# A change to a kernel

A Trainium2 kernel in raw Bass for eight cores. Each change is traced through the code before it is run; then its result is given, and at the end why.

## The inputs

From the reference program:

~~~python
D_MODEL = 1024
BATCH = 1
SEQ = 1024
DEPTH = 1
HEAD_DIM = 64
N_Q_HEADS = 8
N_KV_HEADS = 2
Q_PER_KV = N_Q_HEADS // N_KV_HEADS
ATTN_WIDTH = N_Q_HEADS * HEAD_DIM
KV_WIDTH = N_KV_HEADS * HEAD_DIM
WINDOW = 128
BLOCK = 128
ROPE_THETA = 500000.0
ROT_DIM = HEAD_DIM // 4
POOL_WINDOWS = (2, 4, 8, 16)
N_POOL_GROUPS = len(POOL_WINDOWS)
POOL_WIDTH = D_MODEL - ATTN_WIDTH
POOL_GROUP_WIDTH = POOL_WIDTH // N_POOL_GROUPS
MIX_WIDTH = ATTN_WIDTH + POOL_WIDTH
IN_PROJ_WIDTH = ATTN_WIDTH + 2 * KV_WIDTH + POOL_WIDTH
D_FF = 2816
FFN_RESIDUAL_WEIGHT = 0.5
LN_EPS = 1e-5
DEEPNORM_ALPHA = (2.0 * DEPTH) ** 0.25
DEEPNORM_BETA = (8.0 * DEPTH) ** -0.25
N_SUBLAYERS = 3
ADA_WIDTH = 3 * N_SUBLAYERS * D_MODEL
NEG_INF = -1e30
kernel_name = "hymba_swa_sink_multiscale_pool_macaron_deepnorm_adaln"
_drawn_inputs = setup_inputs
def setup_inputs(seed: int = 0) -> dict:
    key = jax.random.key(seed)
    ks = jax.random.split(key, 24)
    L, D = DEPTH, D_MODEL
    def nrm(k, shape, scale):
        return jax.random.normal(k, shape, jnp.float32) * scale
    v_cols = jnp.ones((IN_PROJ_WIDTH,), jnp.float32).at[
        ATTN_WIDTH + KV_WIDTH:ATTN_WIDTH + 2 * KV_WIDTH].set(DEEPNORM_BETA)
    return {
        "x": nrm(ks[0], (BATCH, SEQ, D), 1.0),
        "c": nrm(ks[1], (BATCH, D), 1.0),
        "w_ada": nrm(ks[2], (L, D, ADA_WIDTH), 0.1 * D ** -0.5),
        "b_ada": nrm(ks[3], (L, ADA_WIDTH), 0.01),
        "ffn1_w1": nrm(ks[4], (L, D, D_FF), D ** -0.5),
        "ffn1_w3": nrm(ks[5], (L, D, D_FF), D ** -0.5),
        "ffn1_w2": nrm(ks[6], (L, D_FF, D), DEEPNORM_BETA * D_FF ** -0.5),
        "ln1_g": 1.0 + nrm(ks[7], (L, D), 0.05),
        "ln1_b": nrm(ks[8], (L, D), 0.05),
        "w_in": nrm(ks[9], (L, D, IN_PROJ_WIDTH), D ** -0.5) * v_cols,
        "b_in": nrm(ks[10], (L, IN_PROJ_WIDTH), 0.01),
        "attn_sinks": nrm(ks[11], (L, N_Q_HEADS), 0.5),
        "w_pool": nrm(ks[12], (L, N_POOL_GROUPS, POOL_GROUP_WIDTH, POOL_GROUP_WIDTH), POOL_GROUP_WIDTH ** -0.5),
        "pool_scale": 1.0 + nrm(ks[13], (L, POOL_WIDTH), 0.1),
        "w_out": nrm(ks[14], (L, MIX_WIDTH, D), DEEPNORM_BETA * MIX_WIDTH ** -0.5),
        "b_out": nrm(ks[15], (L, D), 0.01),
        "ln2_g": 1.0 + nrm(ks[16], (L, D), 0.05),
        "ln2_b": nrm(ks[17], (L, D), 0.05),
        "ffn2_w1": nrm(ks[18], (L, D, D_FF), D ** -0.5),
        "ffn2_w3": nrm(ks[19], (L, D, D_FF), D ** -0.5),
        "ffn2_w2": nrm(ks[20], (L, D_FF, D), DEEPNORM_BETA * D_FF ** -0.5),
        "ln3_g": 1.0 + nrm(ks[21], (L, D), 0.05),
        "ln3_b": nrm(ks[22], (L, D), 0.05),
    }
def setup_inputs(seed=0):
    import zlib
    import numpy as np
    out = dict(_drawn_inputs(seed))
    spreads = {}
    factors = {'b_ada': 8.0, 'b_in': 21.408, 'attn_sinks': 30.059, 'b_out': 7.036}
    for name, (base, spread) in spreads.items():
        noise = np.random.default_rng([zlib.crc32(name.encode()), seed]).standard_normal(out[name].shape)
        drawn = base * np.exp(spread * noise) if base else spread * noise
        out[name] = __import__('jax').numpy.asarray(drawn.astype(out[name].dtype))
    for name, factor in factors.items():
        out[name] = (out[name] * factor).astype(out[name].dtype)
    return out
~~~

## The kernel

This version passes the check below. Parts that the changes do not touch are left out, as marked.

~~~python
import concourse.bass as bass
from concourse import mybir
from contextlib import ExitStack
NCORES = 8
P = 128
D = 1024
S = 1024
KC = D // P
H = 512
FF = 2816
BLOCKS = FF // (2 * P)
HEAD = 64
# ... lines 13 to 18 left out
PREV, OWN = 0, 1
ZA, ZB, ZC = BLOCKS, BLOCKS + 1, BLOCKS + 2
G0 = BLOCKS + 3
PANELS = G0 + BLOCKS
Z_COLS = {ZA: (0, 512), ZB: (512, 512), ZC: (1024, 256)}
Z_K, Z_V, Z_Q = 0, 128, 512
Z_POOL = (256, 384, 1024, 1152)
Z_PREV_W = 768
# ... lines 27 to 63 stand in the diff
PLACE = {what: n for n, what in enumerate(STREAM)}
QUARTERED = 6
V_BADA, V_G1, V_B1, V_G2, V_B2, V_BOUT, V_PS = 0, 72, 80, 88, 96, 104, 112
NV = 116
T_ID, T_OWN, T_OWN_T, T_PREV_T, T_ROPE, T_FLAG, T_NEG = 0, 128, 256, 384, 512, 576, 577
NT = 578
U1, U2P, U2O, U3 = 0, 8, 12, 16
def above(eng, sem, n):
    if n > 0:
        eng.wait_ge(sem, n)
def layer(nc, t, o_out):
# ... lines 75 to 77 left out
    def at(name, shape, dtype, offset=None):
# ... lines 79 to 84 left out
        return nc.alloc_sbuf_tensor_at(name, shape, dtype, offset=offset)
# ... lines 86 to 91 left out
    u_hi = at("u_hi", [P, 2, KC, P], f32r)
    u_lo = at("u_lo", [P, 2, KC, P], f32r)
    h = [at(f"h{i}", [P, D], f32) for i in range(2)]
    tmp = at("tmp", [P, D], f32)
# ... lines 96 to 100 left out
    gated = at("gated", [P, 2, 2 * P], f32)
    gt_hi = [at(f"gt_hi{i}", [P, 2, P], f32r) for i in range(2)]
    gt_lo = [at(f"gt_lo{i}", [P, 2, P], f32r) for i in range(2)]
    tables = at("tables", [P, NT], f32)
    vec = at("vec", [P, NV], f32)
    ones = at("ones", [P, P], f32)
    mods = at("mods", [P, 9 * KC], f32)
    coef = at("coef", [P, 3, 2, KC], f32)
# ... lines 109 to 135 left out
    ident = tables[:, T_ID:T_ID + P]
    z = (z_prev, z_own)
    ctx = ExitStack()
    with ctx:
        ps = ctx.enter_context(nc.psum_tensor("ps", [P, 8, H], f32))
        def sem(name):
            return ctx.enter_context(nc.semaphore(name))
        raw_in = [[sem(f"raw_in{s}_{q}") for q in range(GROUPS)] for s in range(RAW)]
        w2_in = [sem(f"w2_in{s}") for s in range(2)]
        vec_in, c_in, tables_in, x_in, sinks_in, mix_in = (sem(n) for n in ("vec_in", "c_in", "tables_in", "x_in", "sinks_in", "mix_in"))
        ones_ok, c_ok, warm_ok, c_spread = sem("ones_ok"), sem("c_ok"), sem("warm_ok"), sem("c_spread")
        high_ok, low_ok = sem("high_ok"), sem("low_ok")
        w2h_ok, w2l_ok = sem("w2h_ok"), sem("w2l_ok")
        ada_sum, mod_ok, coef_ok = sem("ada_sum"), sem("mod_ok"), sem("coef_ok")
        spread_done, gate_ok = sem("spread_done"), sem("gate_ok")
        x_t, u32_ok, uh_ok, u_ready = sem("x_t"), sem("u32_ok"), sem("uh_ok"), sem("u_ready")
        up_done, silu_ok, g_ok, t_done, gh_ok, gl_ok, down_done = (sem(n) for n in (
            "up_done", "silu_ok", "g_ok", "t_done", "gh_ok", "gl_ok", "down_done"))
# ... lines 154 to 157 left out
        diff_done, diff_ok, pool_done, pooled_ok = (sem(n) for n in ("diff_done", "diff_ok", "pool_done", "pooled_ok"))
        sink_ok, sc_done, prev_ok, sel_ok, max_ok, neg_ok, sd_ok, exp_ok, den_ok, rec_ok, prob_ok = (sem(n) for n in (
            "sink_ok", "sc_done", "prev_ok", "sel_ok", "max_ok", "neg_ok", "sd_ok", "exp_ok", "den_ok", "rec_ok", "prob_ok"))
        pt_done, pt_ok, pv_done, attn_ok, turned_ok = (sem(n) for n in ("pt_done", "pt_ok", "pv_done", "attn_ok", "turned_ok"))
# ... lines 162 to 167 stand in the diff
        def part_of(cols, bank):
            return ps[:, bank, 0:cols.stop - cols.start]
        NORM_BANKS = ((0, 1), (6, 7), (6, 7), (6, 7))
        RES_BANKS = {1: (6, 7), 2: (0, 1)}
        def step(e):
            if e < E2:
                return 0, GATINGS[e][0], GATINGS[e][1], GATINGS[e][0]
            return 1, e - E2, OWN, G0 + e - E2
        def panel_used(w):
            if w < BLOCKS:
                return up_done, GATINGS.index((w, OWN)) + 1
            if w < G0:
                return z_done, {ZA: 2, ZB: 3, ZC: 5}[w]
            return up_done, E2 + w - G0 + 1
# ... lines 182 to 185 left out
        def w2_used(v):
            return down_through(GATINGS.index((v, OWN)) if v < BLOCKS else E2 + v - BLOCKS)
        def used(n):
            kind, x = STREAM[n]
            return {"w": panel_used(x), "wo": (part_done, PARTS_BEFORE[2] + 1 + 2 * x), "ada": (ada_sum, GROUPS * (x + 1))}[kind]
        def landed(eng, n, q):
            if n < QUARTERED:
                eng.wait_ge(raw_in[n % RAW][q], 16 * (n // RAW + 1))
            else:
                eng.wait_ge(raw_in[n % RAW][0], 16 * (n // RAW + 1))
        def width(w):
            return Z_COLS[w][1] if w in Z_COLS else H
# ... lines 198 to 211 stand in the diff
                dst = raw[n % RAW]
                if kind == "ada":
                    dst, src = piece[n % RAW], t["ada"][x]
                elif kind == "wo":
                    src = t["w_out"][x]
                elif x < BLOCKS:
                    src = t["up"][0, x]
                elif x < G0:
                    src = t["w_in"][:, :, Z_COLS[x][0]:Z_COLS[x][0] + Z_COLS[x][1]]
                    dst = dst[:, :, 0:width(x)]
# ... lines 222 to 229 stand in the diff
                    sp.dma_start(dst[:, :, :], src).then_inc(raw_in[n % RAW][0], 16)
            def load_w2(v):
                if v == BLOCKS:
                    sp.wait_ge(pv_done, 2)
                elif v >= 2 and v != BLOCKS + 1:
# ... lines 235 to 250 stand in the diff
            sp.wait_ge(stored, 32)
        @block.gpsimd
        def _(pool):
            pool.memset(ones[:, :], 1.0).then_inc(ones_ok, 1)
            pool.memset(half_pow, -0.5).then_inc(ones_ok, 1)
            def rows(dst, name, landed):
                pool.dma_start(dst, t[name].broadcast_to([P, t[name].shape[1]])).then_inc(landed, 16)
            pool.wait_ge(ada_sum, EARLY * GROUPS)
            rows(sinks[:, 0:NH], "sinks", sinks_in)
# ... lines 260 to 264 left out
            rows(b_in[:, :], "b_in", mix_in)
# ... lines 266 to 270 left out
            rows(g3_row, "ln3_g", last_in)
            rows(b3_row, "ln3_b", last_in)
            power(3)
        @block.tensor
        def _(pe):
            def panel_product(out, w, tile, k0, k1, base=None, per=2, first=False, last=KC - 1):
# ... lines 277 to 283 stand in the diff
                    pe.matmul(out, x_h, high[hs][:, k, 0:n], start=(k == 0), stop=False)
                    pe.matmul(out, x_h, low[ls][:, k, 0:n], start=False, stop=False)
# ... lines 286 to 296 stand in the diff
                    return mm
            def gated_transposes(e):
                pe.wait_ge(g_ok, e + 1)
                if e >= 2:
                    pe.wait_ge(gl_ok, e - 1)
# ... lines 302 to 308 stand in the diff
                v = BLOCKS * f + i
                s, last = v % 2, i == BLOCKS - 1
                pe.wait_ge(gl_ok, e + 1)
                pe.wait_ge(w2l_ok, 2 * v + 2)
                for cols, at_bank in PARTS[tile if f == 0 else 3]:
                    out = part_of(cols, at_bank)
                    for j in range(2):
                        pe.matmul(out, gt_hi[e % 2][:, j], w2_hi[s][:, j, cols], start=(i == 0 and j == 0), stop=False)
                        pe.matmul(out, gt_hi[e % 2][:, j], w2_lo[s][:, j, cols], start=False, stop=False)
                        mm = pe.matmul(out, gt_lo[e % 2][:, j], w2_hi[s][:, j, cols], start=False, stop=(last and j == 1))
                    if last:
                        mm.then_inc(part_done, 1)
                if not last:
                    mm.then_inc(down_done, 1)
            def spread(g, half, out):
                unit = GATES[g]
                pe.wait_ge(mod_ok, 2 * (pieces_of(unit) - 1 + half))
                for c in range(KC // 2):
                    k = unit * KC + KC // 2 * half + c
                    mm = pe.transpose(ps[:, out, c * P:(c + 1) * P], mods[:, k:k + 1].broadcast_to([P, P]), ident)
                mm.then_inc(spread_done, 1)
            def norm_transposes(l, tile):
                for k in range(KC):
                    if k % 4 == 0:
                        pe.wait_ge(n_ok, 2 * l + k // 4 + 1)
                    mm = pe.transpose(ps[:, NORM_BANKS[l][k // 4], k % 4 * P:(k % 4 + 1) * P], h[tile][:, k * P:(k + 1) * P], ident)
                    if k % 4 == 3:
                        mm.then_inc(nt_done, 1)
            def residual_transposes(l):
                for half in range(2):
                    pe.wait_ge(turned_ok, 8 * (l - 1) + 4 * half + 4)
                    for c in range(4):
                        mm = pe.transpose(ps[:, RES_BANKS[l][half], c * P:(c + 1) * P], turned[:, 4 * half + c], ident)
                    mm.then_inc(res_t, 1)
            pe.wait_ge(ones_ok, 2)
            pe.wait_ge(c_in, 16)
            for half in range(2):
                mm = pe.matmul(ps[:, TR + half], ones[0:1, :], c_one[:, half * H:(half + 1) * H], start=True, stop=True)
            mm.then_inc(c_spread, 1)
            pe.wait_ge(tables_in, 16)
            pe.wait_ge(x_in, 32)
            for k in range(KC):
                for tile in range(2):
                    n = k % 2 * 2 + tile
                    mm = pe.transpose(ps[:, k // 2, n * P:(n + 1) * P], h[tile][:, k * P:(k + 1) * P], ident)
# ... lines 354 to 373 stand in the diff
            down(E2 - 1)
            pe.wait_ge(g_ok, E2)
            def project(w, tile, out, k0=0, k1=KC, base=None):
                mm = panel_product(ps[:, out, 0:width(w)], w, tile, k0, k1, base, first=tile == PREV or w == ZB)
                if k1 == KC:
                    mm.then_inc(z_done, 1)
            project(ZA, PREV, 4, 0, 6, U2P)
            pe.wait_ge(gl_ok, E2)
            norm_transposes(1, OWN)
            project(ZA, PREV, 4, 6, KC, U2P)
            project(ZA, OWN, 0, base=U2O)
            project(ZB, OWN, 1, 0, 4)
            pe.wait_ge(rope_ok, 2)
            for tile in range(2):
                mm = pe.transpose(ps[:, 2, tile * P:(tile + 1) * P], z[tile][:, Z_K:Z_K + P], ident)
            mm.then_inc(kt_done, 1)
# ... lines 390 to 393 left out
            for c in range(PER_KV):
                mm = pe.transpose(ps[:, 3, c * P:(c + 1) * P], z_own[:, Z_Q + c * P:Z_Q + (c + 1) * P], ident)
            mm.then_inc(qt_done, 1)
            pe.wait_ge(z_ok, 1)
            project(ZC, OWN, 4)
            def out_product(part, ks, first, last):
# ... lines 400 to 403 left out
                for k in ks:
                    mm = pe.matmul(out, mixed[:, k], raw[n % RAW][:, k, cols.start - j * H:cols.stop - j * H],
                                   start=(first and k == ks[0]), stop=(last and k == ks[-1]))
                return mm
            def scores(kv):
                rows = slice(kv * HEAD, (kv + 1) * HEAD)
                above(pe, sel_ok, kv)
                for c in range(PER_KV):
                    mm = pe.matmul(ps[:, c // 2, c % 2 * 2 * P:(c % 2 + 1) * 2 * P], q_t[rows, c],
                                   k_t[rows].rearrange("p t n -> p (t n)"), start=True, stop=True)
                mm.then_inc(sc_done, 1)
            def prob_transposes(kv):
                pe.wait_ge(prob_ok, kv + 1)
                for c in range(PER_KV):
                    mm = pe.transpose(ps[:, TR + kv, c * P:(c + 1) * P], probs[:, kv, c], ident)
                mm.then_inc(pt_done, 1)
            def values(kv):
                rows = slice(kv * HEAD, (kv + 1) * HEAD)
                pe.wait_ge(pt_ok, 2 * kv + 2)
                for tile in (OWN, PREV):
                    v = z[tile][:, Z_V + kv * HEAD:Z_V + (kv + 1) * HEAD]
                    mm = pe.matmul(ps[rows, 2], v, pt[:, tile].rearrange("p c n -> p (c n)"), start=(tile == OWN), stop=(tile == PREV))
                mm.then_inc(pv_done, 1)
# ... lines 427 to 434 left out
            for g in range(4):
                for tile in range(2):
                    mm = pe.matmul(ps[:, 2, g * P:(g + 1) * P], pool_group(tile, g), window[:, tile, g],
                                   start=(tile == 0), stop=(tile == 1))
            mm.then_inc(diff_done, 1)
            scores(1)
            pe.wait_ge(diff_ok, 1)
            for g in range(4):
                mm = pe.matmul(ps[:, 3, g * P:(g + 1) * P], w_pool[:, g], diff_t[:, g], start=True, stop=True)
            mm.then_inc(pool_done, 1)
# ... lines 445 to 450 left out
            spread(1, 0, 3)
            pe.wait_ge(sel_ok, 2)
            spread(1, 1, 0)
            values(1)
            for part in PARTS[2][1:]:
                out_product(part, (4, 5, 6, 7), True, False)
            pe.wait_ge(attn_ok, 2)
# ... lines 458 to 464 stand in the diff
                if i > 0:
# ... lines 466 to 478 stand in the diff
            def high_part(w, q0, q1):
                n, width_w = PLACE["w", w], width(w)
                if w >= HIGH and q0 == 0:
                    act.wait_ge(*panel_used(w - HIGH))
                for q in range(q0, q1):
                    landed(act, n, q)
                    k = slice(2 * q, 2 * q + 2)
                    act.activation(high[w % HIGH][:, k, 0:width_w], raw[n % RAW][:, k, 0:width_w], ACT.Copy).then_inc(high_ok, 1)
            def w2_high(v, j):
                if j == 0:
                    act.wait_ge(w2_in[v % 2], 16 * (v // 2 + 1))
                    if v >= 2:
                        act.wait_ge(*w2_used(v - 2))
                act.activation(w2_hi[v % 2][:, j], w2_raw[v % 2][:, j], ACT.Copy).then_inc(w2h_ok, 1)
            def silu(e):
# ... lines 494 to 505 stand in the diff
                act.wait_ge(coef_ok, 3 * sub)
                for k in range(KC):
                    if k % 4 == 0:
                        act.wait_ge(nt_done, 2 * l + k // 4 + 1)
                    act.activation(tmp[:, k * P:(k + 1) * P], ps[:, NORM_BANKS[l][k // 4], k % 4 * P:(k % 4 + 1) * P], ACT.Identity,
                                   bias=coef[:, sub, 1, k:k + 1], scale=coef[:, sub, 0, k:k + 1]).then_inc(u32_ok, 1)
            def residual(l):
                act.wait_ge(keep_ok, 5)
                act.wait_ge(u_ready, (U2O, U3)[l - 1] + KC // 2)
                for k in range(KC):
                    act.activation(turned[:, k], ps[:, NORM_BANKS[l][k // 4], k % 4 * P:(k % 4 + 1) * P], ACT.Identity,
                                   bias=keep[:, l - 1, 1, k:k + 1], scale=keep[:, l - 1, 0, k:k + 1]).then_inc(turned_ok, 1)
            def residual_store(l):
                for half in range(2):
                    act.wait_ge(res_t, 2 * (l - 1) + half + 1)
                    act.activation(h[0][:, half * H:(half + 1) * H], ps[:, RES_BANKS[l][half]], ACT.Copy).then_inc(res_ok, 1)
            def gate_store(g, half, bank):
                act.wait_ge(spread_done, 2 * g + half + 1)
                if g > 0:
                    act.wait_ge(gated_sum, PARTS_BEFORE[g + 1])
                act.activation(gate[:, half * H:(half + 1) * H], ps[:, bank], ACT.Copy,
                               scale=1.0 if GATES[g] == GT2 else 0.5).then_inc(gate_ok, 1)
            def spread_gate(e):
                if e in SPREAD_AT:
                    gate_store(*SPREAD_AT[e], TR + e % 2)
# ... lines 531 to 533 left out
            load_table(ACT.Silu)
            act.wait_ge(c_spread, 1)
            act.activation(c_row[:, :], ps[:, TR:TR + 2].rearrange("p b n -> p (b n)"), ACT.Silu).then_inc(c_ok, 1)
            for q in range(EARLY):
                act.wait_ge(mod_ok, 2 * (q + 1))
# ... lines 539 to 557 stand in the diff
                gated_high(2 * i)
                high_part(i + 1, 2, 4)
                spread_gate(2 * i + 1)
                silu(2 * i + 1)
                for j in range(2):
                    w2_high(i + 1, j)
                gated_high(2 * i + 1)
                spread_gate(2 * i + 2)
            e = E2 - 4
            silu(e)
            high_part(BLOCKS - 1, 0, 4)
            gated_high(e)
            silu(e + 1)
# ... lines 571 to 586 left out
            act.activation(k_t[:, :, :], ps[:, 2, 0:2 * P].rearrange("p (t n) -> p t n", t=2), ACT.Copy).then_inc(kt_ok, 1)
            act.wait_ge(qt_done, 1)
            act.activation(q_t[:, :, :], ps[:, 3].rearrange("p (c n) -> p c n", c=PER_KV), ACT.Copy).then_inc(qt_ok, 1)
            def pooled():
                act.wait_ge(pool_done, 1)
                for g in range(4):
                    act.activation(mixed[:, 4 + g], ps[:, 3, g * P:(g + 1) * P], ACT.Copy, scale=vec[:, V_PS + g:V_PS + g + 1]).then_inc(pooled_ok, 1)
            def prev_scores(kv):
                act.wait_ge(sc_done, kv + 1)
                src = ps[:, 0:2].rearrange("p b (c k) -> p (b c) k", c=2)[:, :, 0:P]
                act.activation(probs[:, kv], src, ACT.Identity, bias=tables[:, T_NEG:T_NEG + 1],
                               scale=tables[:, T_FLAG:T_FLAG + 1]).then_inc(prev_ok, 1)
# ... lines 599 to 605 left out
            def attended(kv):
                rows = slice(kv * HEAD, (kv + 1) * HEAD)
                act.wait_ge(pv_done, kv + 1)
                act.activation(mixed[rows, 0:PER_KV], ps[rows, 2].rearrange("p (c n) -> p c n", c=PER_KV), ACT.Copy).then_inc(attn_ok, 1)
# ... lines 610 to 612 left out
            act.activation(diff_t[:, :, :], ps[:, 2].rearrange("p (g n) -> p g n", g=4), ACT.Copy).then_inc(diff_ok, 1)
# ... lines 614 to 617 left out
            load_table(ACT.Silu)
            attended(0)
            gate_store(1, 0, 3)
            gate_store(1, 1, 0)
            high_part(G0, 0, 1)
            attended(1)
# ... lines 624 to 630 stand in the diff
                silu(e)
                for j in range(2):
                    w2_high(BLOCKS + i, j)
                if i + 2 < BLOCKS:
                    high_part(G0 + i + 2, 0, 2)
                if i == 0:
                    residual_store(2)
# ... lines 638 to 644 stand in the diff
                for j in range(j0, j1):
                    dve.wait_ge(w2h_ok, 2 * v + j + 1)
# ... lines 647 to 656 stand in the diff
                for g in range(g0, g1):
                    if a < EARLY:
                        out = coef[:, 0, g // 2, 2 * a + g % 2:2 * a + g % 2 + 1]
                    else:
                        k = unit_half(a)[0] * KC + GROUPS * unit_half(a)[1] + g
                        out = mods[:, k:k + 1]
                    landed(dve, n, g)
                    row = piece[n % RAW][:, g]
                    dve.scalar_tensor_tensor(row, row, 1.0, c_row[:, :], ALU.mult, ALU.mult, accum_out=out).then_inc(ada_sum, 1)
            def ada_store(a):
                dve.wait_ge(ada_sum, GROUPS * (a + 1))
                if a < EARLY:
                    for x, (unit, plus) in enumerate(((SC1, 1.0), (SH1, 0.0))):
                        b = V_BADA + unit * KC + 2 * a
                        y = coef[:, 0, x, 2 * a:2 * a + 2]
                        dve.scalar_tensor_tensor(y, y, plus, vec[:, b:b + 2], ALU.add, ALU.add).then_inc(mod_ok, 1)
                    return
                unit, half = unit_half(a)
                b = unit * KC + GROUPS * half
                y = mods[:, b:b + GROUPS]
                dve.scalar_tensor_tensor(y, y, 1.0 if unit in GATES else 0.0, vec[:, V_BADA + b:V_BADA + b + GROUPS],
                                         ALU.add, ALU.add).then_inc(mod_ok, 2)
            def coefs(s):
# ... lines 680 to 682 left out
                dve.wait_ge(mod_ok, 2 * pieces_of((SC2, SC3)[s - 1]))
                dve.scalar_tensor_tensor(a, sc, 1.0, g, ALU.add, ALU.mult).then_inc(coef_ok, 1)
                dve.scalar_tensor_tensor(b, sc, 1.0, beta, ALU.add, ALU.mult).then_inc(coef_ok, 1)
                dve.wait_ge(coef_ok, 3 * s - 1)
                dve.tensor_tensor(b, b, sh, ALU.add).then_inc(coef_ok, 1)
            def keep_coefs(l):
                g, beta = (vec[:, v:v + KC] for v in ((V_G1, V_B1), (V_G2, V_B2))[l - 1])
                dve.tensor_scalar(keep[:, l - 1, 0], g, ALPHA, None, ALU.mult).then_inc(keep_ok, 1)
                if l == 2:
                    dve.tensor_scalar(keep[:, 1, 1], beta, ALPHA, None, ALU.mult).then_inc(keep_ok, 1)
                    return
                bias = small[:, 64:64 + KC]
                dve.wait_ge(mod_ok, 2 * pieces_of(GT2))
                dve.tensor_tensor(bias, mods[:, GT2 * KC:(GT2 + 1) * KC], vec[:, V_BOUT:V_BOUT + KC], ALU.mult).then_inc(keep_ok, 1)
                dve.wait_ge(keep_ok, 4)
                dve.scalar_tensor_tensor(keep[:, 0, 1], beta, ALPHA, bias, ALU.mult, ALU.add).then_inc(keep_ok, 1)
# ... lines 699 to 705 stand in the diff
                for pair in range(KC // 2):
                    u = tmp[:, 2 * pair * P:(2 * pair + 2) * P].rearrange("p (k n) -> p k n", k=2)
                    x_h, x_l = u_hi[:, tile, 2 * pair:2 * pair + 2], u_lo[:, tile, 2 * pair:2 * pair + 2]
                    dve.wait_ge(u32_ok, KC * (l + 1) + 2 * pair + 2)
                    dve.tensor_copy(x_h, u).then_inc(uh_ok, 1)
                    dve.wait_ge(uh_ok, KC + KC // 2 * l + pair + 1)
                    dve.tensor_tensor(x_l, u, x_h.bitcast(f32), ALU.subtract).then_inc(u_ready, 1)
            def norm_stats(l):
                x = h[0] if l == 0 else h[1]
                dve.wait_ge(gate_ok, (2, 2, 4, 6)[l])
                dve.wait_ge(u_ready, (U2P, U2O, U3, U3 + KC // 2)[l])
                before = PARTS_BEFORE[l]
                for i, (cols, bank) in enumerate(PARTS[l]):
                    dve.wait_ge(part_done, before + i + 1)
                    dve.tensor_tensor(tmp[:, cols], part_of(cols, bank), gate[:, cols], ALU.mult).then_inc(gated_sum, 1)
                    dve.wait_ge(gated_sum, before + i + 1)
                    if l >= 2:
                        dve.wait_ge(res_ok, 2 * (l - 2) + cols.start // H + 1)
                        dve.tensor_tensor(x[:, cols], tmp[:, cols], h[0][:, cols], ALU.add).then_inc(ln_in, 1)
                    else:
                        dve.scalar_tensor_tensor(x[:, cols], x[:, cols], ALPHA, tmp[:, cols], ALU.mult, ALU.add).then_inc(ln_in, 1)
# ... lines 727 to 731 left out
                dve.tensor_scalar(var_eps, mean_var[:, 1:2], EPS, None, ALU.add).then_inc(ln_var, 1)
            def normalise(l):
                x = h[0] if l == 0 else h[1]
                dve.wait_ge(ln_rstd, l + 1)
# ... lines 736 to 765 stand in the diff
                gate_product(2 * i)
                low_part(dve, i + 1, 0, 2)
                for a, g in sums[:n // 4]:
                    ada(a, g, g + 1)
                gated_low(2 * i)
                for a in sums_in(i - 1)[1]:
                    ada_store(a)
                for a, g in sums[n // 4:n - n // 3]:
                    ada(a, g, g + 1)
                gate_product(2 * i + 1)
                low_part(dve, i + 1, 2, 4)
                for a, g in sums[n - n // 3:]:
                    ada(a, g, g + 1)
                gated_low(2 * i + 1)
# ... lines 780 to 791 left out
            dve.tensor_scalar(neg_sinks, sinks[:, 0:NH], -1.0, None, ALU.mult).then_inc(sink_ok, 1)
# ... lines 793 to 811 left out
            def z_store(n):
# ... lines 813 to 818 left out
                dve.tensor_tensor(z[tile][:, to:to + cn], ps[:, z_bank[n], 0:cn], b_in[:, c0:c0 + cn], ALU.add).then_inc(z_ok, 1)
            def rotate(r, tile, c0, heads, stored_z):
                x = z[tile][:, c0:c0 + heads * HEAD].rearrange("p (h d) -> p h d", h=heads)
                half = HEAD // 8
# ... lines 823 to 828 left out
                dve.tensor_tensor(straight, x[:, :, 0:2 * half], cos, ALU.mult).then_inc(rope_part, 1)
                dve.tensor_tensor(crossed[:, :, 0:half], x[:, :, half:2 * half], sin[:, :, 0:half], ALU.mult).then_inc(rope_part, 1)
                dve.tensor_tensor(crossed[:, :, half:2 * half], x[:, :, 0:half], sin[:, :, half:2 * half], ALU.mult).then_inc(rope_part, 1)
                dve.wait_ge(rope_part, 3 * (r + 1))
                dve.tensor_tensor(x[:, :, 0:2 * half], straight, crossed, ALU.add).then_inc(rope_ok, 1)
            def softmax(kv):
# ... lines 835 to 841 left out
                dve.scalar_tensor_tensor(neg_max[kv], row_max[kv], -HEAD ** -0.5, neg_sinks[:, PER_KV * kv:PER_KV * (kv + 1)],
                                         ALU.mult, ALU.min).then_inc(neg_ok, 1)
                dve.wait_ge(neg_ok, kv + 1)
                dve.tensor_tensor(sink_sh[kv], neg_max[kv], sinks[:, PER_KV * kv:PER_KV * (kv + 1)], ALU.add).then_inc(sd_ok, 1)
            def probabilities(kv):
# ... lines 847 to 851 left out
                dve.tensor_tensor(probs[:, kv], probs[:, kv], recip[kv].unsqueeze(2).broadcast_to([P, PER_KV, P]), ALU.mult).then_inc(prob_ok, 1)
            def masked(kv):
                dve.wait_ge(pt_done, kv + 1)
                above(dve, pv_done, kv)
                for tile, m in ((OWN, T_OWN_T), (PREV, T_PREV_T)):
                    dve.tensor_tensor(pt[:, tile], ps[:, TR + kv].rearrange("p (c n) -> p c n", c=PER_KV),
                                      tables[:, m:m + P].unsqueeze(1).broadcast_to([P, PER_KV, P]), ALU.mult).then_inc(pt_ok, 1)
# ... lines 859 to 881 left out
            for a in ADA_MIX:
                ada_store(a)
            coefs(2)
            low_part(dve, G0, 0, 4)
            norm_stats(2)
            normalise(2)
            low_part(dve, G0 + 1, 0, 1)
            input_parts(2, OWN)
            low_part(dve, G0 + 1, 1, 4)
            for e in range(E2, E2 + BLOCKS):
                i = e - E2
                gate_product(e)
# ... lines 894 to 907 stand in the diff
                x = h[1][:, cols]
                dve.scalar_tensor_tensor(x, x, mean_var[:, 0:1], g3_row[:, cols], ALU.subtract, ALU.mult).then_inc(centred, 1)
                if half == 0:
                    dve.wait_ge(ln_rstd, 4)
                dve.wait_ge(centred, half + 1)
                dve.scalar_tensor_tensor(x, x, rstd, b3_row[:, cols], ALU.mult, ALU.add).then_inc(out_ok, 1)
def _tables(core):
    import numpy as np
    i, j = np.arange(P)[:, None], np.arange(P)[None, :]
    tables = np.zeros((P, NT), np.float32)
    tables[:, T_ID:T_ID + P] = i == j
    tables[:, T_OWN:T_OWN + P] = j <= i
    tables[:, T_OWN_T:T_OWN_T + P] = i <= j
# ... lines 921 to 937 left out
def kernel(**inputs):
# ... lines 939 to 950 left out
    ada = v["w_ada"].T.reshape(9, KC, P, D)
    early = [np.concatenate([ada[u, 2 * q:2 * q + 2] for u in (SC1, SH1)]) for q in range(EARLY)]
    late = [ada[unit, GROUPS * half:GROUPS * (half + 1)] for unit, half in map(unit_half, range(EARLY, PIECES))]
    up, down = [], []
    for f in ("ffn1", "ffn2"):
        w1, w3 = (v[f + n].reshape(D, BLOCKS, 2 * P) for n in ("_w1", "_w3"))
        up.append(np.concatenate([w1, w3], axis=2).reshape(KC, P, BLOCKS, H).transpose(2, 1, 0, 3))
# ... lines 958 to 972 left out
    for core in range(NCORES):
        rows = np.stack([x[core - 1] if core else np.zeros_like(x[0]), x[core]])
        tables, window = _tables(core)
# ... lines 976 to 982 left out
~~~

## The check

Each version is built for the chip and then run in the instruction-level simulator with its race detector on. The run must end, and the outputs must be finite and agree with the reference within bounds. A version can fail by a data race, a semaphore race, a deadlock, NaN or inf, wrong values, a read of memory that it has not written, or a refusal by the build. The simulator fills memory that was never written with NaN and refuses most reads of bytes that still belong to an earlier tile. The race detector takes semaphore waits and drains, with what follows from them, as order. Queue order serves between TensorE's matmuls and transposes, except in the row-tile case below; on another engine it does not order a compute instruction's write after an earlier compute instruction's read, whatever the distance. It also counts as data races, when nothing orders them, two engines on one PSUM bank and 32-partition quadrant, reads included; two matmuls from different row tiles of one tiling mode into one bank and quadrant; and two Pool instructions in which different Q7 cores both read or both write the same 16 partitions, the cores being counted from each operand's start partition. A wait on an engine's compute instruction covers its earlier compute instructions. Most reads of SBUF or PSUM bytes last written under another tensor's name are refused, padding included.

## Change 1, to the kernel above

~~~diff
--- before.py
+++ after.py
@@ -27,37 +27,41 @@
 GATINGS = [(b, tile) for b in range(BLOCKS - 2) for tile in (PREV, OWN)]
 GATINGS += [(b, tile) for tile in (PREV, OWN) for b in (BLOCKS - 2, BLOCKS - 1)]
 E2 = len(GATINGS)
-BUSY = range(1, BLOCKS - 2)
+FIRST = 2
+FRONT = 2 * FIRST
+BUSY = range(FIRST, BLOCKS - 2)
 GROUPS = H // P
 EARLY = 4
 SH1, SC1, GT1, SH2, SC2, GT2, SH3, SC3, GT3 = range(9)
-LATE = (GT1, GT2, SH2, SC2, SH3, SC3, GT3)
+LATE = (GT1, SH2, SC2, GT2, SH3, SC3, GT3)
 GATES = (GT1, GT2, GT3)
 PIECES = EARLY + 2 * len(LATE)
 def unit_half(a):
     return LATE[(a - EARLY) // 2], (a - EARLY) % 2
 def pieces_of(unit):
     return EARLY + 2 * (LATE.index(unit) + 1)
-ADA_AHEAD = {2: (4,), 3: (5,), 4: (6, 7), 5: (8,), 6: (9, 10), 7: (11,), 8: (12, 13)}
-SUMS_IN = {2: 4, 3: 6, 4: 6, 5: 6, 6: 6, 7: 6, 8: 6}
-ADA_LAST, ADA_MIX, ADA_END = 14, (15, 16), 17
+ADA_AHEAD = {2: (4,), 3: (5,), 4: (6, 7), 5: (8,), 6: (9,), 7: (10, 11), 8: (12,)}
+SUMS_IN = {2: 4, 3: 6, 4: 6, 5: 6, 6: 6, 7: 4, 8: 4}
+ADA_LAST, ADA_MIX, ADA_END = 13, (14, 15), (16, 17)
 def sums_in(b):
     before, through = (sum(n for x, n in SUMS_IN.items() if x < b + y) for y in (0, 1))
     return [(EARLY + n // GROUPS, n % GROUPS) for n in range(before, through)], range(EARLY + before // GROUPS, EARLY + through // GROUPS)
 SPREAD_AT = {11: (0, 0), 12: (0, 1)}
 def stream():
-    order = [("ada", 0), ("ada", 1), ("ada", 2), ("w", 0), ("ada", 3), ("w", 1), ("w2", 0), ("w", 2), ("w2", 1)]
-    for b in BUSY:
+    order = [("ada", 0), ("w", 0), ("w", 1), ("ada", 1), ("ada", 2), ("ada", 3), ("w2", 0), ("w", 2), ("w2", 1)]
+    for b in range(1, BLOCKS - 2):
         ahead = [("ada", a) for a in ADA_AHEAD.get(b + 1, ())]
         order += ahead[:1] + [("w2", b + 1), ("w", b + 2)] + ahead[1:]
-    order += [("ada", ADA_LAST), ("w", ZA), ("w2", BLOCKS - 1), ("w", ZB), ("w", ZC)] + [("ada", a) for a in ADA_MIX]
+    order += [("ada", ADA_LAST), ("w2", BLOCKS - 1), ("w", ZA), ("w", ZB), ("w", ZC)] + [("ada", a) for a in ADA_MIX]
     order += [("wo", 0), ("wo", 1)] + [("w", w) for w in range(G0, G0 + 3)] + [("w2", BLOCKS), ("w2", BLOCKS + 1)]
-    order += [("w", G0 + b) for b in range(3, 7)]
+    order += [("w", G0 + b) for b in range(3, 6)]
     for b in range(2, BLOCKS):
-        order += [("w2", BLOCKS + b)] + ([("w", G0 + b + 5)] if b + 5 < BLOCKS else [])
-        if b == BLOCKS - 4:
-            order.append(("ada", ADA_END))
+        order += [("w2", BLOCKS + b)] + ([("w", G0 + b + 4)] if b + 4 < BLOCKS else [])
+        if b in ADA_END_AT:
+            order.append(("ada", ADA_END[ADA_END_AT.index(b)]))
     return order
+ADA_END_AT = (3, 6)
+ADA_SUMS = ((4, 5), (7, 8))
 RAW, HIGH = 6, 2
 ORDER = stream()
 STREAM = [what for what in ORDER if what[0] != "w2"]
@@ -162,6 +166,12 @@
         res_t, res_ok, keep_ok = sem("res_t"), sem("res_ok"), sem("keep_ok")
         last_in, centred, out_ok, stored = sem("last_in"), sem("centred"), sem("out_ok"), sem("stored")
         UP, TR = 4, 6
+        def up_bank(e):
+            return UP + (e if e < FRONT else e % 2)
+        def tr_bank(e):
+            return 2 + e if e < 2 else TR + e % 2
+        def tick(w, q):
+            return FIRST * q + w + 1 if w < FIRST else 4 * w + q + 1
         halves, parts = (slice(0, H), slice(H, D)), (slice(0, H), slice(H, H + 2 * P), slice(H + 2 * P, D))
         PARTS = [list(zip(cols, banks)) for cols, banks in ((halves, (0, 1)), (halves, (2, 3)), (parts, (4, 5, 1)), (halves, (2, 3)))]
         PARTS_BEFORE = [sum(len(p) for p in PARTS[:l]) for l in range(5)]
@@ -198,14 +208,14 @@
         def low_part(eng, w, q0, q1):
             s = PLACE["w", w] % RAW
             for q in range(q0, q1):
-                eng.wait_ge(high_ok, 4 * w + q + 1)
+                eng.wait_ge(high_ok, tick(w, q))
                 k, n = slice(2 * q, 2 * q + 2), width(w)
                 eng.tensor_tensor(low[s][:, k, 0:n], raw[s][:, k, 0:n], high[w % HIGH][:, k, 0:n].bitcast(f32),
                                   ALU.subtract).then_inc(low_ok, 1)
         block = ctx.enter_context(nc.Block())
         @block.sync
         def _(sp):
-            def load(n):
+            def load(n, only=None):
                 kind, x = STREAM[n]
                 if n >= RAW:
                     sp.wait_ge(*used(n - RAW))
@@ -222,8 +232,8 @@
                 else:
                     src = t["up"][1, x - G0]
                 if n < QUARTERED:
-                    rows = src.shape[1] // GROUPS
-                    for q in range(GROUPS):
+                    for q in range(GROUPS) if only is None else (only,):
+                        rows = src.shape[1] // GROUPS
                         part = slice(q * rows, (q + 1) * rows)
                         sp.dma_start(dst[:, part], src[:, part]).then_inc(raw_in[n % RAW][q], 16)
                 else:
@@ -235,16 +245,21 @@
                     sp.wait_ge(*w2_used(v - 2))
                 sp.dma_start(w2_raw[v % 2][:, :, :], t["down"][v // BLOCKS, v % BLOCKS]).then_inc(w2_in[v % 2], 16)
             sp.dma_start(c_one, t["c"]).then_inc(c_in, 16)
-            for kind, x in ORDER:
+            load(PLACE["ada", 0])
+            sp.dma_start(vec[:, :], t["vec"]).then_inc(vec_in, 16)
+            sp.dma_start(tables[:, :], t["tables"]).then_inc(tables_in, 16)
+            for tile in range(2):
+                sp.dma_start(h[tile][:, :], t["x_rows"][tile]).then_inc(x_in, 16)
+            for q in range(EARLY):
+                if q > 0:
+                    load(PLACE["ada", q])
+                for w in range(FIRST):
+                    load(PLACE["w", w], q)
+            for kind, x in ORDER[QUARTERED:]:
                 if kind == "w2":
                     load_w2(x)
-                    continue
-                load(PLACE[kind, x])
-                if (kind, x) == ("ada", 0):
-                    sp.dma_start(vec[:, :], t["vec"]).then_inc(vec_in, 16)
-                    sp.dma_start(tables[:, :], t["tables"]).then_inc(tables_in, 16)
-                    for tile in range(2):
-                        sp.dma_start(h[tile][:, :], t["x_rows"][tile]).then_inc(x_in, 16)
+                else:
+                    load(PLACE[kind, x])
             for half, cols in enumerate(halves):
                 sp.wait_ge(out_ok, half + 1)
                 sp.dma_start(o_out[:, cols], h[1][:, cols]).then_inc(stored, 16)
@@ -277,7 +292,7 @@
                 hs, ls, n = w % HIGH, PLACE["w", w] % RAW, width(w)
                 for k in range(k0, k1):
                     if k % 2 == 0 and first:
-                        pe.wait_ge(low_ok, 4 * w + k // 2 + 1)
+                        pe.wait_ge(low_ok, tick(w, k // 2))
                     if base is not None and k % per == 0:
                         pe.wait_ge(u_ready, base + k // per + 1)
                     x_h, x_l = u_hi[:, tile, k], u_lo[:, tile, k]
@@ -286,11 +301,11 @@
                     mm = pe.matmul(out, x_l, high[hs][:, k, 0:n], start=False, stop=(k == last))
                 return mm
             def bank(e):
-                return ps[:, UP + e % 2]
+                return ps[:, up_bank(e)]
             def up(e, k0=0, k1=KC, base=None):
                 f, i, tile, w = step(e)
-                if k0 == 0 and e >= 2:
-                    pe.wait_ge(g_ok, e - 1)
+                if k0 == 0:
+                    pe.wait_ge(g_ok, e - 3 if e < FRONT + 2 else e - 1)
                 mm = panel_product(bank(e), w, tile, k0, k1, base, first=tile == PREV or f == 1)
                 if k1 == KC:
                     mm.then_inc(up_done, 1)
@@ -302,7 +317,7 @@
                 if e in SPREAD_AT:
                     pe.wait_ge(gate_ok, 2 * SPREAD_AT[e][0] + SPREAD_AT[e][1] + 1)
                 for j in range(2):
-                    mm = pe.transpose(ps[:, TR + e % 2, j * P:(j + 1) * P], gated[:, e % 2, j * P:(j + 1) * P], ident)
+                    mm = pe.transpose(ps[:, tr_bank(e), j * P:(j + 1) * P], gated[:, e % 2, j * P:(j + 1) * P], ident)
                 mm.then_inc(t_done, 1)
             def down(e):
                 f, i, tile, w = step(e)
@@ -354,20 +369,31 @@
                 if k % 2 == 1:
                     mm.then_inc(x_t, 1)
             for q in range(EARLY):
-                for tile in range(2):
-                    mm = panel_product(bank(tile), 0, tile, 2 * q, 2 * q + 2, U1, per=1, first=tile == PREV)
+                for e in range(FRONT):
+                    f, i, tile, w = step(e)
+                    mm = panel_product(bank(e), w, tile, 2 * q, 2 * q + 2, U1, per=1, first=tile == PREV)
                     if q == EARLY - 1:
                         mm.then_inc(up_done, 1)
             gated_transposes(0)
-            for e in range(2, E2):
+            gated_transposes(1)
+            down(0)
+            gated_transposes(2)
+            down(1)
+            gated_transposes(3)
+            up(4)
+            down(2)
+            up(5, 0, 4)
+            gated_transposes(4)
+            up(5, 4, KC)
+            down(3)
+            down(4)
+            for e in range(FRONT + 2, E2):
                 up(e, 0, 4)
                 gated_transposes(e - 1)
                 if e in SPREAD_AT:
                     pe.wait_ge(gl_ok, e - 1)
                     spread(*SPREAD_AT[e], TR + e % 2)
                 up(e, 4, KC)
-                if e == 2:
-                    down(0)
                 down(e - 1)
             gated_transposes(E2 - 1)
             norm_transposes(0, PREV)
@@ -458,7 +484,6 @@
             for part in PARTS[2]:
                 out_product(part, (0, 1, 2, 3), False, True).then_inc(part_done, 1)
             norm_transposes(2, OWN)
-            spread(2, 0, 0)
             for e in range(E2, E2 + BLOCKS):
                 i = e - E2
                 up(e, 0, 4, U3 if i == 0 else None)
@@ -466,13 +491,13 @@
                     gated_transposes(e - 1)
                 up(e, 4, KC, U3 if i == 0 else None)
                 if i == 0:
-                    pe.wait_ge(gate_ok, 5)
                     residual_transposes(2)
                 else:
                     down(e - 1)
             gated_transposes(E2 + BLOCKS - 1)
             pe.wait_ge(res_ok, 4)
-            spread(2, 1, 1)
+            for half in range(2):
+                spread(2, half, half)
             down(E2 + BLOCKS - 1)
         @block.scalar
         def _(act):
@@ -494,12 +519,12 @@
                 act.wait_ge(up_done, e + 1)
                 if e >= 2:
                     act.wait_ge(t_done, e - 1)
-                act.activation(gated[:, e % 2], ps[:, UP + e % 2, 0:2 * P], ACT.Silu).then_inc(silu_ok, 1)
+                act.activation(gated[:, e % 2], ps[:, up_bank(e), 0:2 * P], ACT.Silu).then_inc(silu_ok, 1)
             def gated_high(e):
                 act.wait_ge(t_done, e + 1)
                 if e >= 2:
                     act.wait_ge(*down_through(e - 2))
-                src = ps[:, TR + e % 2, 0:2 * P].rearrange("p (j n) -> p j n", j=2)
+                src = ps[:, tr_bank(e), 0:2 * P].rearrange("p (j n) -> p j n", j=2)
                 act.activation(gt_hi[e % 2][:, :, :], src, ACT.Copy).then_inc(gh_ok, 1)
             def modulate(l):
                 sub = 1 + l // 2
@@ -539,19 +564,26 @@
                 act.wait_ge(x_t, q + 1)
                 above(act, u_ready, 2 * q - 2)
                 for k in (2 * q, 2 * q + 1):
-                    act.activation(tmp[:, k % 4 * 2 * P:(k % 4 + 1) * 2 * P], ps[:, q, k % 2 * 2 * P:(k % 2 + 1) * 2 * P], ACT.Identity,
-                                   bias=coef[:, 0, 1, k:k + 1], scale=coef[:, 0, 0, k:k + 1]).then_inc(u32_ok, 1)
-                if q == 2:
-                    high_part(0, 0, 4)
-            high_part(1, 0, 4)
+                    src, m = ps[:, q, k % 2 * 2 * P:(k % 2 + 1) * 2 * P], coef[:, 0]
+                    act.activation(tmp[:, k % 4 * 2 * P:(k % 4 + 1) * 2 * P], src, ACT.Identity,
+                                   bias=m[:, 1, k:k + 1], scale=m[:, 0, k:k + 1]).then_inc(u32_ok, 1)
+                    act.activation(u_hi[:, :, k], src.rearrange("p (t n) -> p t n", t=2), ACT.Identity,
+                                   bias=m[:, 1, k:k + 1], scale=m[:, 0, k:k + 1]).then_inc(uh_ok, 1)
+                for w in range(FIRST):
+                    high_part(w, q, q + 1)
             silu(0)
             silu(1)
             gated_high(0)
             for j in range(2):
                 w2_high(0, j)
             gated_high(1)
+            silu(2)
+            silu(3)
+            high_part(2, 0, 4)
+            gated_high(2)
             for j in range(2):
                 w2_high(1, j)
+            gated_high(3)
             for i in BUSY:
                 silu(2 * i)
                 high_part(i + 1, 0, 2)
@@ -624,7 +656,6 @@
             high_part(G0, 1, 4)
             high_part(G0 + 1, 0, 4)
             modulate(2)
-            gate_store(2, 0, 0)
             residual(2)
             for e in range(E2, E2 + BLOCKS):
                 i = e - E2
@@ -638,7 +669,8 @@
                 gated_high(e)
                 if i + 2 < BLOCKS:
                     high_part(G0 + i + 2, 2, 4)
-            gate_store(2, 1, 1)
+            for half in range(2):
+                gate_store(2, half, half)
         @block.vector
         def _(dve):
             def w2_low(v, j0, j1):
@@ -647,10 +679,10 @@
                     dve.tensor_tensor(w2_lo[v % 2][:, j], w2_raw[v % 2][:, j], w2_hi[v % 2][:, j].bitcast(f32), ALU.subtract).then_inc(w2l_ok, 1)
             def gate_product(e):
                 dve.wait_ge(silu_ok, e + 1)
-                dve.tensor_tensor(gated[:, e % 2], gated[:, e % 2], ps[:, UP + e % 2, 2 * P:4 * P], ALU.mult).then_inc(g_ok, 1)
+                dve.tensor_tensor(gated[:, e % 2], gated[:, e % 2], ps[:, up_bank(e), 2 * P:4 * P], ALU.mult).then_inc(g_ok, 1)
             def gated_low(e):
                 dve.wait_ge(gh_ok, e + 1)
-                src = ps[:, TR + e % 2, 0:2 * P].rearrange("p (j n) -> p j n", j=2)
+                src = ps[:, tr_bank(e), 0:2 * P].rearrange("p (j n) -> p j n", j=2)
                 dve.tensor_tensor(gt_lo[e % 2][:, :, :], src, gt_hi[e % 2][:, :, :].bitcast(f32), ALU.subtract).then_inc(gl_ok, 1)
             def ada(a, g0=0, g1=GROUPS):
                 n = PLACE["ada", a]
@@ -699,7 +731,6 @@
             def first_input(k):
                 u = tmp[:, k % 4 * 2 * P:(k % 4 + 1) * 2 * P].rearrange("p (t n) -> p t n", t=2)
                 dve.wait_ge(u32_ok, k + 1)
-                dve.tensor_copy(u_hi[:, :, k], u).then_inc(uh_ok, 1)
                 dve.wait_ge(uh_ok, k + 1)
                 dve.tensor_tensor(u_lo[:, :, k], u, u_hi[:, :, k].bitcast(f32), ALU.subtract).then_inc(u_ready, 1)
             def input_parts(l, tile):
@@ -736,30 +767,26 @@
                 for cols in halves:
                     dve.tensor_scalar(x[:, cols], x[:, cols], mean_var[:, 0:1], rstd, ALU.subtract, ALU.mult).then_inc(n_ok, 1)
             dve.wait_ge(c_ok, 1)
-            ada(0)
-            dve.wait_ge(vec_in, 16)
-            ada_store(0)
-            for q in (1, 2):
-                ada(q, 0, 2)
-                first_input(2 * q - 2)
-                first_input(2 * q - 1)
-                ada(q, 2, 4)
+            for q in range(EARLY):
+                ada(q)
+                if q == 0:
+                    dve.wait_ge(vec_in, 16)
                 ada_store(q)
-            first_input(4)
-            first_input(5)
-            low_part(dve, 0, 0, 4)
-            ada(3)
-            ada_store(3)
-            first_input(6)
-            first_input(7)
-            low_part(dve, 1, 0, 2)
+                low_part(dve, 0, q, q + 1)
+                first_input(2 * q)
+                first_input(2 * q + 1)
+                low_part(dve, 1, q, q + 1)
             gate_product(0)
-            low_part(dve, 1, 2, 4)
             gate_product(1)
             gated_low(0)
             w2_low(0, 0, 2)
             gated_low(1)
+            gate_product(2)
+            gate_product(3)
+            gated_low(2)
+            low_part(dve, 2, 0, 4)
             w2_low(1, 0, 2)
+            gated_low(3)
             for i in BUSY:
                 sums = sums_in(i)[0]
                 n = len(sums)
@@ -894,14 +921,16 @@
                 w2_low(BLOCKS + i, 0, 2)
                 if i + 2 < BLOCKS:
                     low_part(dve, G0 + i + 2, 0, 2)
-                if i == BLOCKS - 2:
-                    ada(ADA_END, 2, 4)
-                    ada_store(ADA_END)
+                for n, a in enumerate(ADA_END):
+                    if i == ADA_SUMS[n][1]:
+                        ada(a, 2, 4)
+                        ada_store(a)
                 gated_low(e)
                 if i + 2 < BLOCKS:
                     low_part(dve, G0 + i + 2, 2, 4)
-                if i in (BLOCKS - 4, BLOCKS - 3):
-                    ada(ADA_END, i + 4 - BLOCKS, i + 5 - BLOCKS)
+                for n, a in enumerate(ADA_END):
+                    if i == ADA_SUMS[n][0]:
+                        ada(a, 0, 2)
             norm_stats(3)
             dve.wait_ge(last_in, 32)
             for half, cols in enumerate(halves):
~~~

### Trace

**Step 1. Hunks.**
- 27: FIRST=2, FRONT=4, BUSY=range(2,9); GT2 moves within LATE; ADA_AHEAD, SUMS_IN, ADA_LAST/MIX/END and the load order change.
- 162: new `up_bank`, `tr_bank`, `tick`.
- 198, 277: `high_ok` and `low_ok` thresholds use `tick`.
- 208, 222, 235: `load(n, only)`; quartered loads of w0 and w1 interleave with ada1 to ada3.
- 286, 302: PE banks and the `g_ok` wait.
- 354: the PE front runs four products, then a hand-ordered sequence of transposes, ups and downs.
- 458, 466: spread of gate 2 moves to the end.
- 494, 539: ACT banks; ACT writes `u_hi`; new front order.
- 624, 638: gate stores of gate 2 move.
- 647, 699, 736: DVE banks, the removed copy, new front order.
- 894: two ADA_END pieces.

**Step 2. Stream order and load slots.** With BLOCKS=11, the first six ORDER entries are ada0, w0, w1, ada1, ada2, ada3, all streamed, so `ORDER[QUARTERED:]` starts at w2 0. Is each of the 24 quarters loaded once? ada0 gives four. Each q gives one quarter of w0 and one of w1, and ada1 to ada3 give four each: 24. STREAM[6]=w2-panel takes slot 0 and waits `ada_sum`≥4; STREAM[7]=ada4 waits `up_done`≥2; STREAM[8]=w3 waits `up_done`≥4. `raw_in[0][0]` reaches 32, as `landed` expects for n=6. ADA_END_AT is defined before `ORDER = stream()`. The loads hold.

**Step 3. Ada accounting.** SUMS_IN totals 4+6+6+6+6+4+4=36, nine pieces, 4 to 12. Then 13, 14 and 15, 16 and 17 follow, and PIECES=18. Block 2 sums piece 4; block 3 sums piece 5 and half of 6; block 8 sums piece 12. For i=2, `sums_in(1)[1]` is range(4,4), empty. GT1 is pieces 4 and 5, stored in blocks 3 and 4, before `spread` at e=11 needs `mod_ok`≥10. Consistent.

**Step 4. tick.** ACT issues `high_part(w,q,q+1)` with w inside q: w0q0=1, w1q0=2, ..., w1q3=8. `FIRST*q+w+1` gives the same numbers. DVE issues low parts in the same order. `low_part(dve, 2, 0, 4)` gives 9 to 12, and tick(2,q)=9+q. Matches.

**Step 5. Does ACT writing `u_hi` race?** ACT increments `uh_ok` once per k. DVE waits `uh_ok`≥k+1 before reading, then increments `u_ready`; PE reads after `u_ready`. The next writer of the same `tmp` half waits `above(act, u_ready, 2*q-2)`. An Identity activation into an f32r SBUF tensor has the same kind of output as the Copy into `high`. Ordered.

**Step 6. Front banks.** Products 0 to 3 use banks 4, 5, 6, 7. Banks 6 and 7 earlier held the c spread, read by ACT before `c_ok`; DVE waits `c_ok` before any `low_ok`, and PE waits `low_ok`. Transposes 0 and 1 go to banks 2 and 3. ACT reads x there until `uh_ok` 8, which PE's `u_ready` 8 covers. `down(1)` writes banks 2 and 3; it waits `gl_ok`≥2, and `gated_low(1)` follows `gh_ok`≥2, so both readers are finished. Transpose 2 writes bank 6 after `g_ok`≥3, which covers `silu(2)` and `gate_product(2)`. `up(4)` waits `g_ok`≥1 for bank 4, `up(5)` waits 2 for bank 5, and `up(6)` waits 5. `tr_bank(4)`=6 waits `gl_ok`≥3. No bank is left open.

**Step 7. Do the three engines get through the front?** ACT runs silu 0, silu 1, gated_high 0, w2_high(0), gated_high 1, silu 2, silu 3, high_part(2), gated_high 2, w2_high(1), gated_high 3. `gated_high(2)` needs `t_done` 3. PE reaches transpose 2 after `down(0)`, which needs `gl_ok` 1 and `w2l_ok` 2; DVE supplies these before `gated_low(1)` and `gate_product(2)`. `up(4)` needs `low_ok` up to 12, which follows `gated_low(2)`. `down(2)` has v=1 and needs `w2l_ok` 4, from `w2_low(1, 0, 2)`. `down(3)` also has v=1. All are met.

**Step 8. Who splits w2 block 2?** `down(4)` has step(4)=(f=0, i=2, PREV), so v=2 and it waits `pe.wait_ge(w2l_ok, 2 * v + 2)`, that is 6. On ACT the front issues `w2_high(0, j)` and `w2_high(1, j)`, leaving `w2h_ok` at 4. The loop body issues `w2_high(i + 1, j)`. It formerly started at i=1 and so made block 2; BUSY now starts at 2, so its first trip issues `w2_high(3, j)`. Nothing calls `w2_high(2, j)`: the front absorbed trip 1's silus, highs and panel 2, but not its w2 call.

**Step 9. Can `w2l_ok` reach 6 anyway?** DVE's front gives `w2_low(0, 0, 2)` and `w2_low(1, 0, 2)`, total 4. In trip i=2 the printed body is `gate_product(4)`, `low_part(3, 0, 2)`, sums, `gated_low(4)`, stores, sums, `gate_product(5)`, `low_part(3, 2, 4)`, sums, `gated_low(5)`. Any `w2_low` of this trip must be in the omitted lines after that. `gated_low(5)` waits `gh_ok`≥6. ACT's `gated_high(5)` waits `t_done`≥6. Transpose 5 is issued by PE in the loop trip e=6, after `down(4)` in program order. `down(4)` waits `w2l_ok`≥6, which is still 4. The cycle is PE `down(4)` → DVE after `gated_low(5)` → ACT `gated_high(5)` → PE transpose 5 → `down(4)`. It closes whatever block number the omitted `w2_low` names.

**Step 10. Could another engine add to `w2l_ok`?** The only printed increment is inside DVE's `w2_low`. The Pool queue's printed work is memsets, row loads and a power. In the old order the analogous trip, i=1, ended with its omitted lines before `down(4)` was needed, because `gated_low(3)` did not depend on it. The new front has `gated_low(3)` followed directly by trip 2, with no such tail.

**Step 11. Remaining places.** `spread(2, half, half)` writes banks 0 and 1 at the end, after `res_ok`≥4, and `gate_store` waits `spread_done` 5 and 6. ada16 is streamed after G0+7 and summed at i=4 and 5; ada17 is streamed after G0+10 and summed at i=7 and 8. These lie beyond the stop.

**Step 12. Weighing.** The banks, ticks and loads of the front hold in the printed lines. The missing split of w2 block 2 leaves `down(4)` waiting for 6 against a count of 4 on every schedule, early in the first FFN, before any output. No race or uninitialised read was found ahead of it. The forecast is a deadlock.

Verdict before the run: it deadlocks (chance of passing: 3 in 100).

### Result

The version deadlocked.

~~~text
DeadlockException: Deadlock detected!
simulate(): machine quiescent with 38 timeline(s) still parked — deadlock:
  core 0 I-158: parked on SemWait { wait: SyncWait { sync_type: semaphore, id: 155, ant_name: Some("down_done"), wait_mode: sem_ge_imm, wait_value: Some(6), wait_reg: None }, receive_overhead_ns: 0 }
  core 0 I-2263: parked on SemWait { wait: SyncWait { sync_type: semaphore, id: 152, ant_name: Some("t_done"), wait_mode: sem_ge_imm, wait_value: Some(6), wait_reg: None }, receive_overhead_ns: 4 }
  core 0 I-270: parked on SemWait { wait: SyncWait { sync_type: semaphore, id: 161, ant_name: Some("ln_var"), wait_mode: sem_ge_imm, wait_value: Some(1), wait_reg: None }, receive_overhead_ns: 35 }
  core 0 I-2945: parked on SemWait { wait: SyncWait { sync_type: semaphore, id: 153, ant_name: Some("gh_ok"), wait_mode: sem_ge_imm, wait_value: Some(6), wait_reg: None }, receive_overhead_ns: 7 }
[cut]
~~~

## Trying a fix

Steps 8 and 9 found it: block 2 of w2 is never split. The `t_done` 6 and `gh_ok` 6 parks are `gated_high(5)` and `gated_low(5)`; the `down_done` 6 park fits `load_w2(4)`. The list is cut before any `w2l_ok` line. Both front halves need block 2.

~~~diff
--- before.py
+++ after.py
@@ -585,4 +585,6 @@
                 w2_high(1, j)
             gated_high(3)
+            for j in range(2):
+                w2_high(2, j)
             for i in BUSY:
                 silu(2 * i)
@@ -788,4 +790,5 @@
             w2_low(1, 0, 2)
             gated_low(3)
+            w2_low(2, 0, 2)
             for i in BUSY:
                 sums = sums_in(i)[0]
~~~

`w2_high(2, j)` needs `down(0)`, `down(1)` and the load of block 2, none of which depends on DVE trip 2, so `w2h_ok` reaches 6 and the new `w2_low` brings `w2l_ok` to 6 before `down(4)`. The omitted tail of a DVE trip likely splits block i + 1, which keeps both counts aligned. The main risk is a later fault in the moved ada pieces, gate spreads or left-out lines that the deadlock hid. Chance of passing: 80 in 100.

The patched version passed the check.

The pass confirms that splitting block 2 in both fronts clears the deadlock and that it hid no later fault in this run; the patched version was not run on a chip. The patch cures the fault: it supplies the missing data and adds no bare wait. It gives up no part of the change. The forecast guessed at the left-out tail of a DVE trip. Neither hunk was tested alone.

## Why change 1 failed

A wait for a count is met only if the work that raises the count can run without what stands behind the wait. Before the change, `BUSY` began at 1, so `w2_high(i + 1, j)` covered block 2 on ACT, and the matching DVE split was likely in the left-out tail of that trip. The debugging skill page of the Trainium skill lists an unsatisfiable set of semaphore waits as a cause of hangs, so a chip would hang too (not run).

The trace in hindsight. The forecast was right. Step 8 decided it, "Nothing calls `w2_high(2, j)`", and step 9 closed the cycle. Step 9 touches left-out lines at the end of DVE's trip but stays sound, because they come after `gated_low(5)`, and the message shows that wait unmet. Step 10's account of the old trip 1 rests on unseen lines. The deadlock came too early to test the late gate spreads or the two `ADA_END` pieces of step 11. The patched version passes with both in place.

To carry over. When a loop's first trip is moved into a hand-written front, list every call of the old trip on each engine, those indexed `i + 1` included. Then compare each semaphore's total with the first wait that follows the moved work.
